# A change to a kernel

A Trainium2 kernel in raw Bass. Each change is traced through the code before it is run; then its result is given, and at the end why.

## The inputs

From the reference program:

~~~python
D_MODEL = 1024
BATCH = 1
SEQ = 256
DEPTH = 2
CHUNK = 64
D_MIX = D_MODEL
D_POOL = D_MIX // 2
POOL_WINDOWS = (2, 4, 8, 16)
N_POOL_GROUPS = len(POOL_WINDOWS)
POOL_GROUP = D_POOL // N_POOL_GROUPS
D_MLSTM = D_MIX - D_POOL
N_MLSTM_HEADS = 4
MLSTM_HEAD_DIM = D_MLSTM // N_MLSTM_HEADS
CONV_WIDTH = 4
D_IN = D_POOL + 4 * D_MLSTM + 2 * N_MLSTM_HEADS
D_FF_DENSE = ((8 * D_MODEL // 3 + 127) // 128) * 128
N_EXPERTS = 8
TOP_K = 2
D_FF_EXPERT = 7 * D_MODEL // 2
N_DENSE_LAYERS = (DEPTH + 1) // 2
N_MOE_LAYERS = DEPTH // 2
ALPHA = (2 * DEPTH) ** 0.25
BETA = (8 * DEPTH) ** -0.25
LN_EPS = 1e-5
kernel_name = "hybrid_pool_mlstm_moe_deepnorm"
_drawn_inputs = setup_inputs
def setup_inputs(seed: int = 0) -> dict:
    key = jax.random.key(seed)
    ks = jax.random.split(key, 24)
    f32 = jnp.float32
    H = N_MLSTM_HEADS
    nrm = lambda k, shape, scale: jax.random.normal(k, shape, f32) * scale
    x = nrm(ks[0], (BATCH, SEQ, D_MODEL), 1.0)
    w_in = nrm(ks[1], (DEPTH, D_MODEL, D_IN), D_MODEL ** -0.5)
    gate_bias0 = jnp.concatenate([jnp.zeros((H,), f32), jnp.linspace(3.0, 6.0, H, dtype=f32)])
    b_gates = gate_bias0[None, :] + nrm(ks[2], (DEPTH, 2 * H), 0.1)
    conv_w = nrm(ks[3], (DEPTH, CONV_WIDTH, 2 * D_MLSTM), CONV_WIDTH ** -0.5)
    conv_b = nrm(ks[4], (DEPTH, 2 * D_MLSTM), 0.02)
    pool_w = nrm(ks[5], (DEPTH, N_POOL_GROUPS, POOL_GROUP, POOL_GROUP), POOL_GROUP ** -0.5)
    pool_scale = 1.0 + nrm(ks[6], (DEPTH, D_POOL), 0.1)
    mlstm_g = 1.0 + nrm(ks[7], (DEPTH, D_MLSTM), 0.1)
    w_out = nrm(ks[8], (DEPTH, D_MIX, D_MODEL), BETA * D_MIX ** -0.5)
    ln1_g = 1.0 + nrm(ks[9], (DEPTH, D_MODEL), 0.05)
    ln1_b = nrm(ks[10], (DEPTH, D_MODEL), 0.02)
    ln2_g = 1.0 + nrm(ks[11], (DEPTH, D_MODEL), 0.05)
    ln2_b = nrm(ks[12], (DEPTH, D_MODEL), 0.02)
    wg_dense = nrm(ks[13], (N_DENSE_LAYERS, D_MODEL, D_FF_DENSE), D_MODEL ** -0.5)
    wu_dense = nrm(ks[14], (N_DENSE_LAYERS, D_MODEL, D_FF_DENSE), D_MODEL ** -0.5)
    wd_dense = nrm(ks[15], (N_DENSE_LAYERS, D_FF_DENSE, D_MODEL), BETA * D_FF_DENSE ** -0.5)
    w_router = nrm(ks[16], (N_MOE_LAYERS, D_MODEL, N_EXPERTS), D_MODEL ** -0.5)
    b_router = nrm(ks[17], (N_MOE_LAYERS, N_EXPERTS), 0.01)
    wg_exp = nrm(ks[18], (N_MOE_LAYERS, N_EXPERTS, D_MODEL, D_FF_EXPERT), D_MODEL ** -0.5)
    wu_exp = nrm(ks[19], (N_MOE_LAYERS, N_EXPERTS, D_MODEL, D_FF_EXPERT), D_MODEL ** -0.5)
    wd_exp = nrm(ks[20], (N_MOE_LAYERS, N_EXPERTS, D_FF_EXPERT, D_MODEL), BETA * D_FF_EXPERT ** -0.5)
    return {"x": x, "w_in": w_in, "b_gates": b_gates, "conv_w": conv_w, "conv_b": conv_b,
            "pool_w": pool_w, "pool_scale": pool_scale, "mlstm_g": mlstm_g, "w_out": w_out,
            "ln1_g": ln1_g, "ln1_b": ln1_b, "ln2_g": ln2_g, "ln2_b": ln2_b,
            "wg_dense": wg_dense, "wu_dense": wu_dense, "wd_dense": wd_dense,
            "w_router": w_router, "b_router": b_router,
            "wg_exp": wg_exp, "wu_exp": wu_exp, "wd_exp": wd_exp}
def setup_inputs(seed=0):
    import zlib
    import numpy as np
    out = dict(_drawn_inputs(seed))
    spreads = {}
    factors = {'conv_b': 8.0, 'b_router': 18.616}
    for name, (base, spread) in spreads.items():
        noise = np.random.default_rng([zlib.crc32(name.encode()), seed]).standard_normal(out[name].shape)
        drawn = base * np.exp(spread * noise) if base else spread * noise
        out[name] = __import__('jax').numpy.asarray(drawn.astype(out[name].dtype))
    for name, factor in factors.items():
        out[name] = (out[name] * factor).astype(out[name].dtype)
    return out
~~~

## The kernel

This version passes the check below. Parts that the changes do not touch are left out, as marked.

~~~python
from contextlib import ExitStack
import numpy as np
import concourse.bass as bass
from concourse import mybir
F32 = mybir.dt.float32
F32R = mybir.dt.float32r
I32 = mybir.dt.int32
ALU = mybir.AluOpType
ACT = mybir.ActivationFunctionType
AX_X = mybir.AxisListType.X
P = 128
T = 256
TT = T // P
D = 1024
DK = D // P
HALF = 512
# ... lines 17 to 29 left out
FBLK = 512
DENSE_BLOCKS = -(-F_DENSE // FBLK)
BLOCK_COLS = (2048, 1536)
EXP_BLOCKS = len(BLOCK_COLS)
QUARTER = tuple(w // 4 for w in BLOCK_COLS)
Q_CHUNKS = tuple(w // P for w in QUARTER)
B_CHUNKS = tuple(4 * n for n in Q_CHUNKS)
assert sum(BLOCK_COLS) == F_EXP
ALPHA = (2 * LAYERS) ** 0.25
# ... lines 39 to 47 stand in the diff
PAIRS = E // 2
CAP_A = ITEM_CAP[0::2]
BANKS_A = [c // SIDE for c in CAP_A]
UNIT = 2048
RAW = 7
HIGH = 4
# ... lines 54 to 57 left out
MIXER_UNITS = len(MIXER_KINDS)
DENSE_CHUNKS = F_DENSE // P
DENSE_LAST = DENSE_CHUNKS - 4 * (DENSE_BLOCKS - 1)
assert DENSE_LAST == 2
EUNIT = 4096
PER_UNIT = 2
DOWN_PER = EUNIT // D
GATE_UNITS = DK // PER_UNIT
DOWN_UNITS = tuple(n // DOWN_PER for n in B_CHUNKS)
# ... lines 67 to 83 left out
AT = {u: n for n, u in enumerate(UNITS)}
EXTRA = [(kind, b, q) for b in range(EXP_BLOCKS) for kind in "gud"
         for q in range(DOWN_UNITS[b] if kind == "d" else GATE_UNITS)]
assert N_UNITS == 2 * PAIRS * ITEM_UNITS and len(EXTRA) == ITEM_UNITS
def turned_a_after(p, b):
    return ("B", "g", 2) if (p, b) == (PAIRS - 1, EXP_BLOCKS - 1) else ("B", "u", 0)
def turned_b_after(p, b):
    return ("B", "u", GATE_UNITS - 1) if (p, b) == (PAIRS - 1, EXP_BLOCKS - 1) else ("A", "d", 0)
DENSE_UNITS = len(DENSE_ORDER)
MIXER_UNIT0 = [0, MIXER_UNITS + DENSE_UNITS]
DENSE_UNIT0 = MIXER_UNITS
MOE_UNIT0 = 2 * MIXER_UNITS + DENSE_UNITS
# ... lines 96 to 99 left out
def dense_unit(kind, b, half=0):
# ... lines 101 to 106 left out
    return ("d", b - 1, 0) if b else ("g", 1, 0)
SCATTER = {("A", "g", 1): (0, 1), ("A", "g", 2): (2, 3)}
ADD = {("A", "g", 2): (0, 1), ("A", "g", 3): (2, 3)}
STEP_SLOTS_MADE, STEP_SLOTS, STEP_PICKS = ("A", "d", 0), ("A", "d", 2), ("A", "d", 3)
GATHER = {("A", "d", 1): 0, ("A", "d", 2): 1, ("B", "d", 0): 2, ("B", "d", 1): 3}
GATHER_B_FIRST = 2
# ... lines 113 to 144 stand in the diff
C_IOTA = C_ONES + T
C_LT = C_IOTA + P
C_INV = C_LT + E * E
C_CE = C_INV + GROUPS * 16
C_RANK = C_CE + E
C_CAP = C_RANK + E
C_BIG = C_CAP + CANDIDATES
C_SEL = C_BIG + E
C_END = C_SEL + HEADS * P
# ... lines 154 to 166 left out
def build(nc, x_rows, x_cols, front, wgu_0, wgu_1, wd_exp, gates_d, pool_d, ln_d, par_d, consts, out):
    with ExitStack() as ctx:
        def sb(name, shape, dt=F32):
            return ctx.enter_context(nc.sbuf_tensor(name, shape, dt))
        def sem(name):
            return ctx.enter_context(nc.semaphore(name))
        with ExitStack() as front_only:
            def ahead_sb(name, shape, dt=F32R):
                return front_only.enter_context(nc.sbuf_tensor(name, shape, dt))
# ... lines 176 to 180 left out
            parts = ahead_sb("parts", [P, 5 * D])
        with ExitStack() as halves:
            ring_fast = [halves.enter_context(nc.sbuf_tensor(f"ring_fast{s}", [P, EUNIT], F32R)) for s in range(RING)]
# ... lines 184 to 189 left out
        cst = sb("cst", [P, C_END])
# ... lines 191 to 195 left out
        with nc.sbuf_tensor("side_fast", [P, GATE_W + GATE_RAW + POOL_W], F32R) as side_fast:
# ... lines 197 to 206 left out
        with nc.sbuf_tensor("arena_fast", [P, ARENA], F32R) as arena_fast:
# ... lines 208 to 282 left out
        eh_lo, eh_hi = (shaped(arena_fast[:, n * 2048:(n + 1) * 2048], [B_CHUNKS[0], P]) for n in range(2))
        xg_hi = shaped(arena_fast[:, 4096:4096 + DK * P], [DK, P])
# ... lines 285 to 303 left out
        key = on_side([E])
# ... lines 305 to 319 left out
        assert at_side[0] <= GATE_W + GATE_RAW + POOL_W
        xg_lo = shaped(side_fast[:, 0:DK * P], [DK, P])
        order_int = sb("order_int", [P, MAX_ITEMS + 3], I32)
        psum = ctx.enter_context(nc.psum_tensor("bank", [P, 8, HALF], F32))
        bank = [psum[:, n, :] for n in range(8)]
        ident = cst[:, C_ID:C_ID + P]
        tri = cst[:, C_TRI:C_TRI + P]
        ones = cst[:, C_ONES:C_ONES + P]
        ones_t = cst[0:HEADS, C_ONES:C_ONES + T]
        iota = cst[:, C_IOTA:C_IOTA + P]
        eps_col = small[:, 1:2]
        landed = [sem(f"landed{n}") for n in range(RAW)]
        fetched = [sem(f"fetched{n}") for n in range(RING)]
# ... lines 333 to 336 left out
        hi_ready, lo_ready, hi_first, lo_first = map(sem, ("hi_ready", "lo_ready", "hi_first", "lo_first"))
        unit_done, chunk_done, turned, dturn, gates_mm, cols_mm, bcast_mm, score_mm, pooly_mm, pv_mm, ht_mm, \
            logit_mm, pos_mm, first_mm, gather_a, gather_b, eturn_a, eturn_b, scat_mm, st_mm, tail_mm = map(sem, (
                "unit_done", "chunk_done", "turned", "dturn", "gates_mm", "cols_mm", "bcast_mm", "score_mm",
                "pooly_mm", "pv_mm", "ht_mm", "logit_mm", "pos_mm", "first_mm", "gather_a", "gather_b", "eturn_a",
                "eturn_b", "scat_mm", "st_mm", "tail_mm"))
        xf_act, xhi_ready, gate_i, gate_e, gate_l, zqk_ready, qk_ready, u_ready, sig_ready, decay_ready, \
            guard_ready, hstd_ready, yhi_ready, std_ready, dsilu, dhi_ready, esilu, eha_ready, ehn_ready, xg_ready, xgn_first, \
            expo_ready, ysa_ready, ysb_ready, scat_ready, u_copied = map(sem, (
                "xf_act", "xhi_ready", "gate_i", "gate_e", "gate_l", "zqk_ready", "qk_ready", "u_ready",
                "sig_ready", "decay_ready", "guard_ready", "hstd_ready", "yhi_ready", "std_ready", "dsilu",
                "dhi_ready", "esilu", "eha_ready", "ehn_ready", "xg_ready", "xgn_first", "expo_ready", "ysa_ready",
# ... lines 349 to 360 stand in the diff
            tokens_ready = map(sem, ("small_ready", "pool_steps", "convp_ready",
                                    "pool_ready", "mask_ready", "tokens_ready"))
        sel_ready, res_ready, routgb_ready, routsum_mm = map(sem, (
            "sel_ready", "res_ready", "routgb_ready", "routsum_mm"))
        ln_last_in, mean_ready, ysa_first, ysb_first, ysx_first, ysx_ready = map(sem, (
            "ln_last_in", "mean_ready", "ysa_first", "ysb_first", "ysx_first", "ysx_ready"))
# ... lines 367 to 382 left out
        GATE_BANKS, UP_BANKS = (2, 6), (3, 7)
        def dense_turn_bank(b, t):
            return bank[GATE_BANKS[t] if b else SUM_BANKS[t][0]]
        Y_PARTS = [(slice(None), slice(0, 2)), (slice(None), slice(2, 4))] + \
                  [(slice(None), slice(GROUPS, 8), slice(t * P, (t + 1) * P)) for t in range(TT)]
# ... lines 388 to 394 left out
        SUM_A, SUM_B = 0, 6
# ... lines 396 to 399 left out
        WORK_A, GATE_B, UP_B = 0, 4, 6
# ... lines 401 to 410 left out
        def chunk_event(l, kind, c):
            if c == (TT if kind == "v" else 4) - 1:
                return unit_done, mixer_unit(l, kind, 1) + 1
            before = {"v": 0, "q": 1, "k": 4, "p": 7, "o": 10}[kind]
            return chunk_done, CHUNKS0[l] + before + c + 1
        def dense_event(kind, b, t):
            if t == TT - 1:
                return unit_done, dense_unit(kind, b, dense_halves(b) - 1) + 1
# ... lines 419 to 423 left out
        def sum_event(s, t, n):
            l = (s - 1) // 2
            if (t, n) == (TT - 1, 1):
                return unit_done, DENSE_UNIT0 + DENSE_UNITS if s == 2 else mixer_unit(l, "w", 3) + 1
# ... lines 428 to 434 left out
        def done(n):
            return MOE_UNIT0 + n + 1
        def landing(n):
            return fetched[SLOT[n]], 16 * (USE[n] + 1)
        def gathered(p, q):
            return 4 * (p - 1) + q + 1, 4 * (p - 1) + q + 2
        def turns_before(p, b):
# ... lines 442 to 451 stand in the diff
        def low_of(n, part, kind, b):
# ... lines 453 to 459 stand in the diff
            s = u % RING
            return fetched[s], j * (16 * len(range(s, ITEM_UNITS, RING))) + 16 * (
                USES[s] + u // RING + 1)
        def turns_extra(j, b, n):
            return j * EXTRA_TURNS + (MAIN_TURNS + FULL // SIDE * b + n)
        def width_of(kind, b):
            return EUNIT if kind == "d" else PER_UNIT * BLOCK_COLS[b]
        block = ctx.enter_context(nc.Block())
        @block.sync
        def _(sp):
# ... lines 470 to 476 left out
            for n in range(4):
                c = slice(n * FBLK, (n + 1) * FBLK)
# ... lines 479 to 486 left out
            sp.dma_start(cst[:], consts).then_inc(consts_in, 16)
# ... lines 488 to 492 left out
            def fetch(s, kind, b, src, landed_at):
                sp.dma_start(ring[s][:, 0:width_of(kind, b)], src).then_inc(landed_at[0], 16)
            def order_at(k):
                return sp.value_load(order_int[0:1, k], min_val=0, max_val=E - 1)
            def ring_free(s):
                if s in (0, 1, 2):
                    sp.wait_ge(lo_ready, MOE_UNIT0 - 5 + 2 * s)
                elif s == 7:
                    sp.wait_ge(unit_done, MOE_UNIT0 - 4)
                elif s in (4, 6):
                    sp.wait_ge(unit_done, MOE_UNIT0 - 1)
                else:
                    sp.wait_ge(unit_done, MOE_UNIT0)
            experts = {(0, "A"): 0}
            for n in LOADS:
# ... lines 508 to 515 left out
                else:
                    sp.wait_ge(unit_done, done(BEFORE[n]))
# ... lines 518 to 520 left out
            with sp.If(0 < n_over):
                with sp.Fori(0, MAX_OVER) as j:
                    with sp.If(j < n_over):
                        e = order_at(bass.ds(j + (E + 2), 1))
                        for u, (kind, b, q) in enumerate(EXTRA):
                            sp.wait_ge(unit_done, done_extra(j, u - RING if u >= RING else -1))
# ... lines 527 to 529 left out
            sp.wait_ge(unit_done, n_over * ITEM_UNITS + (done(N_UNITS) + max(last_use, last_extra)))
# ... lines 531 to 540 left out
        def _(pool):
# ... lines 542 to 552 left out
            def pooling(l, groups):
# ... lines 554 to 557 left out
                for gr in groups:
# ... lines 559 to 571 left out
                    g.tensor_tensor(u[:, 16:], src[:, 16:], u_raw[:, gr, :], ALU.subtract).then_inc(pool_ready, 1)
# ... lines 573 to 616 left out
        def _(act):
            a = nc.scalar
            at_unit = [0]
            def round_hi(n):
# ... lines 621 to 623 left out
                if n >= HIGH:
                    act.wait_ge(unit_done, n - HIGH + 1)
                if n == 0:
                    a.copy(w_hi[:, 0, 3 * FBLK:], raw_of(0)[:, 3 * FBLK:]).then_inc(hi_ready, 1)
                else:
                    a.copy(w_hi[:, n % HIGH, :], raw_of(n)).then_inc(hi_ready, 1)
            def round_first(n):
                act.wait_ge(first_in[n], 16)
                c = slice(n * FBLK, (n + 1) * FBLK)
                a.copy(w_hi[:, 0, c], raw_of(0)[:, c]).then_inc(hi_first, 1)
# ... lines 634 to 655 left out
            def mixer(l):
# ... lines 657 to 670 left out
                def copies(kind, c0):
                    for c in range(4):
                        act.wait_ge(*chunk_event(l, kind, c))
                        a.copy(zqk[:, c0 + c, PAD:], bank[c][:, 0:T]).then_inc(zqk_ready, 1)
# ... lines 675 to 687 left out
                if l == 0:
                    act.wait_ge(consts_in, 16)
                    a.copy(head_sel, cst[0:HEADS, C_SEL:C_SEL + HEADS * P]).then_inc(sel_ready, 1)
# ... lines 691 to 703 left out
                def pool_input(c):
                    act.wait_ge(*chunk_event(l, "p", c))
                    a.copy(u_raw[:, c, :], bank[c][:, 0:T]).then_inc(u_copied, 1)
# ... lines 707 to 722 left out
                def y_round(at_y):
                    a.copy(y_hi[at_y], yT[at_y]).then_inc(yhi_ready, 1)
# ... lines 725 to 745 left out
            def dense():
# ... lines 747 to 752 left out
                def hidden_hi(b, t):
                    n = dense_chunks(b)
                    act.wait_ge(dturn, TT * b + t + 1)
                    if b >= 2:
                        act.wait_ge(unit_done, dense_unit("d", b - 2, 1) + 1)
# ... lines 758 to 807 left out
            act.wait_ge(logit_ready, 1)
            for t in range(TT):
                a.activation(expo[:, t, :], logit[:, t, :], ACT.Exp, bias=top[:, t:t + 1]).then_inc(expo_ready, 1)
            def take_first():
                act.wait_ge(first_mm, 1)
                a.copy(gathered_of(CAP_A[0])[:, 0:4, :].rearrange("p k c -> p (k c)"),
                       bank[FIRST_BANKS[0]][:, 0:4 * CAP_A[0]]).then_inc(xg_ready, 1)
            def take_first_narrow():
                act.wait_ge(gather_b, 1)
                a.copy(xg_n.rearrange("p k c -> p (k c)"), bank[FIRST_B_BANK]).then_inc(xgn_first, 1)
            def take_both(p, q):
                cap = CAP_A[p]
                act.wait_ge(gather_a, gathered(p, q)[0])
                ks = slice(2 * q, 2 * q + 2)
                both = bank[GATHER_BANK][:, 0:2 * (cap + NARROW)].rearrange("p (k c) -> p k c", k=2)
                a.copy(xg_hi[:, ks, :] if p == SPLIT_PAIR else gathered_of(cap)[:, ks, :], both[:, :, 0:cap])
                a.copy(xg_n[:, ks, :], both[:, :, cap:]).then_inc(xg_ready, 1)
            def gate_silu(to, sums):
                a.activation(to, sums, ACT.Silu).then_inc(esilu, 1)
            def hidden_side(p, b, n):
                at_e = hidden_of(CAP_A[p], b).rearrange("p (j c) t -> p c j t", j=4)[:, :, :, n * SIDE:(n + 1) * SIDE]
                a.copy(at_e, bank[WORK_A + n][:, 0:QUARTER[b]].rearrange("p (c j t) -> p c j t", j=4, t=SIDE)) \
                    .then_inc(eha_ready, 1)
            def hidden_full(b, n):
                at_e = hidden_of(FULL, b)[:, n * Q_CHUNKS[b]:(n + 1) * Q_CHUNKS[b], :]
                a.copy(at_e.rearrange("p c t -> p (c t)"), bank[WORK_A + n][:, 0:QUARTER[b]]).then_inc(eha_ready, 1)
            def hidden_high(b, n):
                at_e = eh_hi[:, n * Q_CHUNKS[b]:(n + 1) * Q_CHUNKS[b], :]
                a.copy(at_e.rearrange("p c t -> p (c t)"), bank[WORK_A + n][:, 0:QUARTER[b]]).then_inc(eha_ready, 1)
            def split_high(n):
                if n not in SPLIT_ORDINAL:
# ... lines 839 to 851 stand in the diff
                    if p == SPLIT_PAIR:
                        hidden_high(b, n)
                    else:
                        hidden_side(p, b, n)
            def hidden_narrow(i, b):
                act.wait_ge(eturn_b, i + 1)
                for n in range(2):
                    at_e = eh_n[:, 0:B_CHUNKS[b], :].rearrange("p (h m c) t -> p m c h t", h=2, m=2)[:, n]
                    ins = a.copy(at_e, bank[GATE_B + n][:, 0:QUARTER[b]].rearrange("p (c h t) -> p c h t", h=2, t=NARROW))
                ins.then_inc(ehn_ready, 1)
            def experts():
# ... lines 863 to 868 stand in the diff
                            act.wait_ge(eturn_a, turns_before(p, b))
                        gate_silu(gates_of(BANKS_A[p], b), banks_of(WORK_A, BANKS_A[p], QUARTER[b]))
                    if step == ("B", "g", GATE_UNITS - 1):
                        act.wait_ge(unit_done, done(n))
                        if i:
                            act.wait_ge(eturn_b, i)
                        gate_silu(esg_n[:, :, 0:QUARTER[b]], banks_of(GATE_B, 2, QUARTER[b]))
# ... lines 876 to 881 left out
                    if b == 0 and step == ("A", "d", DOWN_UNITS[b] - 1):
                        act.wait_ge(unit_done, done(n))
                        if CAP_A[p] == FULL:
                            a.copy(shaped(y_a, [2, HALF]), banks_of(SUM_A, 2, HALF)).then_inc(ysa_first, 1)
                        else:
                            a.copy(y_q[:, 0:BANKS_A[p], :], banks_of(SUM_A, BANKS_A[p], D // 4)).then_inc(ysa_first, 1)
                    if b == 0 and step == ("B", "d", DOWN_UNITS[b] - 1):
                        act.wait_ge(unit_done, done(n))
                        a.copy(y_b, bank[SUM_B]).then_inc(ysb_first, 1)
                    if b == 0 and step == STEP_SLOTS:
                        act.wait_ge(st_mm, p + 1)
                        if p:
                            act.wait_ge(scat_mm, 4 * p)
# ... lines 895 to 901 stand in the diff
                for u, (kind, b, q) in enumerate(EXTRA):
                    if kind == "g" and q == GATE_UNITS - 1:
                        act.wait_ge(unit_done, done_extra(j, u))
                        act.wait_ge(eturn_a, turns_extra(j, b, 0))
                        if b == 0:
                            act.wait_ge(scat_mm, 4 * j + 4 * (PAIRS - 1))
                        gate_silu(gates_of(4, b), banks_of(WORK_A, 4, QUARTER[b]))
# ... lines 909 to 912 left out
                    if kind == "d" and b == 0 and q == DOWN_UNITS[b] - 1:
                        act.wait_ge(unit_done, done_extra(j, u))
                        a.copy(shaped(y_x, [2, HALF]), banks_of(SUM_A, 2, HALF)).then_inc(ysx_first, 1)
                act.wait_ge(st_mm, j + (PAIRS + 1))
                a.copy(scat_x, bank[GATHER_BANK][:, 0:T]).then_inc(scat_ready, 1)
# ... lines 918 to 930 left out
        def _(dve):
# ... lines 932 to 934 left out
            def subtract_lo(n):
                if n >= FRONT_UNITS:
                    return
                if n == 0:
                    dve.wait_ge(hi_ready, 1)
                    v.tensor_tensor(w_lo[:, 0, 3 * FBLK:], raw_of(0)[:, 3 * FBLK:],
                                    w_hi[:, 0, 3 * FBLK:].bitcast(F32), ALU.subtract).then_inc(lo_ready, 1)
                    return
                dve.wait_ge(hi_ready, n + 1)
                if n >= SPLIT:
                    dve.wait_ge(unit_done, n - SPLIT + 1)
                v.tensor_tensor(w_lo[:, n % SPLIT, :], raw_of(n), w_hi[:, n % HIGH, :].bitcast(F32),
                                ALU.subtract).then_inc(lo_ready, 1)
# ... lines 948 to 962 left out
            def x_low_half(s, t, n):
                dve.wait_ge(xhi_ready, x_half(s, t, n))
                at_x = (slice(None), slice(4 * n, 4 * n + 4), slice(t * P, (t + 1) * P))
                v.tensor_tensor(x_lo[at_x], xf[:, t, 4 * n:4 * n + 4, :], x_hi[at_x].bitcast(F32),
                                ALU.subtract).then_inc(xlo_ready, 1)
# ... lines 968 to 1120 left out
            def normalise(s, t):
# ... lines 1122 to 1126 left out
                v.tensor_scalar(work[:, t, :], work[:, t, :], mv[:, t, 0:1], rstd[:, t, 1:2],
                                ALU.subtract, ALU.mult).then_inc(xhat_ready, 1)
            def dense():
# ... lines 1130 to 1135 left out
                def hidden_lo(b, t):
# ... lines 1137 to 1139 left out
                    v.tensor_tensor(dh_lo[at_h], dense_turn_bank(b, t)[:, 0:n * P].rearrange("p (j c) -> p j c", c=P),
                                    dh_hi[at_h].bitcast(F32), ALU.subtract).then_inc(dlo_ready, 1)
# ... lines 1142 to 1247 left out
            v.tensor_scalar(chosen.rearrange("p t e -> p (t e)"), rank.rearrange("p t e -> p (t e)"),
                            TOP_K - 0.5, None, ALU.is_lt).then_inc(chosen_ready, 1)
            row_shifted(1)
            dve.wait_ge(chosen_ready, 1)
            st.then(v.tensor_reduce(top, logit, AX_X, ALU.max))
            v.tensor_scalar(top, top, -1.0, None, ALU.mult).then_inc(logit_ready, 1)
# ... lines 1254 to 1346 left out
            def add_scattered(scattered, n, q, sums, first):
                t, half = divmod(q, 2)
                dve.wait_ge(scattered, n)
                c = slice(half * HALF, (half + 1) * HALF)
                if first:
                    v.scalar_tensor_tensor(out=work[:, t, c], in0=tokens[:, t, c], scalar=ALPHA, in1=sums[:, :],
                                           op0=ALU.mult, op1=ALU.add).then_inc(acc_done, 1)
                else:
                    v.tensor_tensor(work[:, t, c], work[:, t, c], sums[:, :], ALU.add).then_inc(acc_done, 1)
            def hidden(gates, sums):
                v.tensor_tensor(gates, gates, sums, ALU.mult).then_inc(eh_ready, 1)
            def hidden_low(b):
                for n in range(4):
                    dve.wait_ge(eha_ready, turns_before(SPLIT_PAIR, b) + n + 1)
                    cs = slice(n * Q_CHUNKS[b], (n + 1) * Q_CHUNKS[b])
                    v.tensor_tensor(eh_lo[:, cs, :].rearrange("p c t -> p (c t)"), bank[WORK_A + n][:, 0:QUARTER[b]],
                                    eh_hi[:, cs, :].rearrange("p c t -> p (c t)").bitcast(F32), ALU.subtract) \
                        .then_inc(elo_ready, 1)
            def gathered_low(q):
                dve.wait_ge(xg_ready, gathered(SPLIT_PAIR, q)[1])
                ks = slice(2 * q, 2 * q + 2)
                both = bank[GATHER_BANK][:, 0:2 * (FULL + NARROW)].rearrange("p (k c) -> p k c", k=2)
                v.tensor_tensor(xg_lo[:, ks, :], both[:, :, 0:FULL], xg_hi[:, ks, :].bitcast(F32), ALU.subtract) \
                    .then_inc(xglo_ready, 1)
            def split_low(n):
                if n not in SPLIT_ORDINAL:
# ... lines 1373 to 1381 stand in the diff
                for g in range(BANKS_A[p]):
                    for j in range(4):
                        ins = v.tensor_copy(y_a[g * SIDE:(g + 1) * SIDE, j * (D // 4):(j + 1) * (D // 4)],
                                            y_q[j * SIDE:(j + 1) * SIDE, g, :])
                ins.then_inc(ya_placed, 1)
            def experts():
# ... lines 1388 to 1393 stand in the diff
                        hidden(gates_of(BANKS_A[p], b), banks_of(WORK_A, BANKS_A[p], QUARTER[b]))
                    if step == ("B", "u", GATE_UNITS - 1):
                        dve.wait_ge(unit_done, done(n))
                        dve.wait_ge(esilu, 2 * i + 2)
                        hidden(esg_n[:, :, 0:QUARTER[b]], banks_of(UP_B, 2, QUARTER[b]))
                    if b == EXP_BLOCKS - 1 and step == ("A", "d", DOWN_UNITS[b] - 1):
                        dve.wait_ge(unit_done, done(n))
                        dve.wait_ge(ysa_first, p + 1)
                        if CAP_A[p] == FULL:
                            two = shaped(y_a, [2, HALF])
                            v.tensor_tensor(two, two, banks_of(SUM_A, 2, HALF), ALU.add).then_inc(ysa_ready, 1)
                            dve.wait_ge(ysa_ready, p + 1)
                            dve.sem_inc(ya_placed, 1)
                        else:
                            v.tensor_tensor(y_q[:, 0:BANKS_A[p], :], y_q[:, 0:BANKS_A[p], :],
                                            banks_of(SUM_A, BANKS_A[p], D // 4), ALU.add).then_inc(ysa_ready, 1)
                            place_sums(p)
                    if b == EXP_BLOCKS - 1 and step == ("B", "d", DOWN_UNITS[b] - 1):
                        dve.wait_ge(unit_done, done(n))
                        dve.wait_ge(ysb_first, p + 1)
                        v.tensor_tensor(y_b, y_b, bank[SUM_B], ALU.add).then_inc(ysb_ready, 1)
                    if b == 0 and p and step in ADD:
                        for at_q in ADD[step]:
                            add_scattered(scat_mm, 4 * (p - 1) + at_q + 1, at_q, bank[SCATTER_BANKS[at_q]], p == 1)
                    if step == turned_a_after(p, b) and p == SPLIT_PAIR:
                        hidden_low(b)
                    if b == EXP_BLOCKS - 1 and p + 1 == SPLIT_PAIR and step in GATHER:
# ... lines 1421 to 1427 stand in the diff
                for t in range(TT):
                    v.tensor_scalar(pick_x[:, t, :], iota, item_cur[:, 0, t:t + 1], None, ALU.is_equal).then_inc(pick_a, 1)
                for u, (kind, b, q) in enumerate(EXTRA):
                    if kind == "u" and q == GATE_UNITS - 1:
                        dve.wait_ge(unit_done, done_extra(j, u))
                        dve.wait_ge(esilu, j * EXP_BLOCKS + (E * EXP_BLOCKS + b + 1))
                        hidden(gates_of(4, b), banks_of(WORK_A, 4, QUARTER[b]))
                dve.wait_ge(unit_done, done_extra(j, ITEM_UNITS - 1))
                dve.wait_ge(ysx_first, j + 1)
                two = shaped(y_x, [2, HALF])
                v.tensor_tensor(two, two, banks_of(SUM_A, 2, HALF), ALU.add).then_inc(ysx_ready, 1)
# ... lines 1439 to 1442 left out
            v.tensor_copy(gathered_of(CAP_A[0])[:, 4:8, :].rearrange("p k c -> p (k c)"),
                          bank[FIRST_BANKS[1]][:, 0:4 * CAP_A[0]]).then_inc(xgfirst_ready, 1)
# ... lines 1445 to 1479 left out
        def _(pe):
            mm = nc.tensor.matmul
# ... lines 1482 to 1484 left out
            def product(psum, left, right, first, last):
                mm(psum, left[0], right[0], start=first, stop=False)
                mm(psum, left[0], right[1], start=False, stop=False)
                return mm(psum, left[1], right[0], start=False, stop=last)
# ... lines 1489 to 1514 left out
            def mixer(l):
                def chunks(kind, half, free=None, cs=range(4)):
                    if 0 in cs:
                        arrived(mixer_unit(l, kind, half))
                    hi, lo = parts_of(mixer_unit(l, kind, half), FBLK)
                    for c in cs:
# ... lines 1521 to 1526 left out
                        if c == 3:
                            last.then_inc(unit_done, 1)
# ... lines 1529 to 1543 left out
                def values(t, halves_):
                    for half in halves_:
                        n = mixer_unit(l, "v", half)
                        if t == 0 and n:
                            arrived(n)
                        tile_arrived(2 * l, t, half)
                        w = parts_of(n, FBLK)
                        for kk in range(4):
                            last = product(bank[t][:, :], x_parts(4 * half + kk, slice(t * P, (t + 1) * P)),
                                           (w[0][:, kk, :], w[1][:, kk, :]), half == 0 and kk == 0,
                                           half == 1 and kk == 3)
                        if t == TT - 1:
                            last.then_inc(unit_done, 1)
                        elif half == 1:
                            last.then_inc(chunk_done, 1)
                        if l and (t, half) == (0, 0):
                            turn(2 * l, 1)
                def first_values():
# ... lines 1562 to 1572 left out
                    last.then_inc(unit_done, 1)
# ... lines 1574 to 1627 left out
                def project(q, t):
                    w = parts_of(mixer_unit(l, "w", q), D)
                    for half in range(2):
# ... lines 1631 to 1635 left out
                        if (t, half) == (TT - 1, 1):
                            last.then_inc(unit_done, 1)
# ... lines 1638 to 1665 left out
            def dense():
                def gate_up(kind, b, half, t):
# ... lines 1668 to 1671 left out
                    hi, lo = parts_of(unit, n)
                    ks = range(DK) if halves_ == 1 else range(4 * half, 4 * half + 4)
                    psum = bank[(GATE_BANKS if kind == "g" else UP_BANKS)[t]][:, 0:n]
# ... lines 1675 to 1678 left out
                    elif half == 0 and b:
                        pe.wait_ge(dlo_ready, TT * (b - 1) + t + 1)
# ... lines 1681 to 1683 left out
                    if t == TT - 1:
                        last.then_inc(unit_done, 1)
# ... lines 1686 to 1693 left out
                def down(b, half, t):
                    unit = dense_unit("d", b, half)
                    pe.wait_ge(dlo_ready, TT * b + t + 1)
                    arrived(unit)
                    w = parts_of(unit, D)
                    for n in range(2):
# ... lines 1700 to 1705 left out
                        if (t, n) == (TT - 1, 1):
                            last.then_inc(unit_done, 1)
# ... lines 1708 to 1734 left out
                            hidden_turn(DENSE_BLOCKS - 1)
            pe.wait_ge(warm_ready, 1)
            for _ in range(13):
                mm(bank[5][:, 0:P], work[:, 0, 0:P], work[:, 0, 0:P], start=True, stop=True)
            mixer(0)
            dense()
# ... lines 1741 to 1750 stand in the diff
                    mm(bank[1][c:c + 32, :], cst[:, c:c + 32], cst[:, 0:HALF], start=True, stop=True)
            pe.wait_ge(chosen_ready, 1)
            mm(bank[0][:, 2 * E:3 * E], tri, chosen[:, 0, :], start=True, stop=True)
            mm(bank[0][:, 3 * E:4 * E], ones, chosen[:, 0, :], start=True, stop=False)
            mm(bank[0][:, 3 * E:4 * E], tri, chosen[:, 1, :], start=False, stop=True).then_inc(pos_mm, 1)
            mm(bank[1][:, 0:E], ones, chosen[:, 0, :], start=True, stop=False)
            mm(bank[1][:, 0:E], ones, chosen[:, 1, :], start=False, stop=True).then_inc(pos_mm, 1)
            for _ in range(3):
                mm(bank[2][:, 0:T], ident, cst[:, 0:T], start=True, stop=True)
            def gather(picks, ks, sums, width):
                for at_k, k in enumerate(ks):
                    for t in range(TT):
                        last = mm(sums[:, at_k * width:(at_k + 1) * width], tokens[:, t, k * P:(k + 1) * P], picks[:, t, :],
                                  start=t == 0, stop=t == TT - 1)
                return last
            def gather_pair(p, q):
# ... lines 1767 to 1770 left out
                else:
                    pe.wait_ge(xg_ready, gathered(p, q - 1)[1])
                    if p == SPLIT_PAIR:
                        pe.wait_ge(xglo_ready, q)
                gather(picks_of(CAP_A[p]), range(2 * q, 2 * q + 2), bank[GATHER_BANK], CAP_A[p] + NARROW).then_inc(gather_a, 1)
            def gather_narrow():
                pe.wait_ge(pick_b, TT)
                gather(picks_of(CAP_A[0])[:, :, CAP_A[0]:], range(DK), bank[FIRST_B_BANK], NARROW).then_inc(gather_b, 1)
            def scatter_wide(q, p, sums, start):
                t, n = divmod(q, 2)
                rows = slice(0, CAP_A[p])
                mm(sums, scat[rows, 0, t * P:(t + 1) * P], y_a[rows, n * HALF:(n + 1) * HALF], start=start, stop=False)
            def scatter_narrow(q, sums):
                t, n = divmod(q, 2)
                rows = slice(n * NARROW, (n + 1) * NARROW)
                return mm(sums, scat[rows, 1, t * P:(t + 1) * P], y_b[rows, :], start=False, stop=True)
            def scatter_tokens(q):
                t, n = divmod(q, 2)
                mm(bank[TAIL_BANKS[q]], ident, work[:, t, n * HALF:(n + 1) * HALF], start=True, stop=False)
            def products_full(w, b, kind, q):
                if kind == "d":
                    for jj in range(DOWN_PER):
                        j = DOWN_PER * q + jj
                        for n in range(2):
                            last = mm(bank[SUM_A + n], hidden_of(FULL, b)[:, j, :], w[:, jj * D + n * HALF:jj * D + (n + 1) * HALF],
                                      start=j == 0, stop=j == B_CHUNKS[b] - 1)
                else:
                    for kk in range(PER_UNIT):
                        k = PER_UNIT * q + kk
                        for n in range(4):
                            c0 = kk * BLOCK_COLS[b] + n * QUARTER[b]
                            last = mm(bank[WORK_A + n][:, 0:QUARTER[b]], gathered_of(FULL)[:, k, :], w[:, c0:c0 + QUARTER[b]],
                                      start=k == 0, stop=k == DK - 1)
# ... lines 1804 to 1825 stand in the diff
                if kind == "d":
                    for jj in range(DOWN_PER):
                        c = DOWN_PER * q + jj
                        for g in range(BANKS_A[p]):
                            left = hidden_of(cap, b)[:, c, g * SIDE:(g + 1) * SIDE]
                            for j in range(4):
                                c0 = jj * D + j * (D // 4)
                                last = mm(bank[SUM_A + g][j * SIDE:(j + 1) * SIDE, 0:D // 4], left, w[:, c0:c0 + D // 4],
                                          start=c == 0, stop=c == B_CHUNKS[b] - 1)
                else:
                    for kk in range(PER_UNIT):
                        k = PER_UNIT * q + kk
                        for g in range(BANKS_A[p]):
                            left = gathered_of(cap)[:, k, g * SIDE:(g + 1) * SIDE]
                            for j in range(4):
                                c0 = kk * BLOCK_COLS[b] + j * QUARTER[b]
                                last = mm(bank[WORK_A + g][j * SIDE:(j + 1) * SIDE, 0:QUARTER[b]], left, w[:, c0:c0 + QUARTER[b]],
                                          start=k == 0, stop=k == DK - 1)
                last.then_inc(unit_done, 1)
            def unit_wide(n, p, b, kind, q):
                if p == SPLIT_PAIR:
                    products_split(n, b, kind, q)
                else:
                    pe.wait_ge(*landing(n))
                    products_sides(ring[SLOT[n]], p, b, kind, q)
            def unit_narrow(n, b, kind, q):
                pe.wait_ge(*landing(n))
                w = ring[SLOT[n]]
# ... lines 1854 to 1868 left out
                last.then_inc(unit_done, 1)
# ... lines 1870 to 1879 left out
            def start_phase(p, b, stream, kind):
                i = EXP_BLOCKS * p + b
                if (stream, kind) == ("A", "g"):
                    if i == 0:
                        pe.wait_ge(xg_ready, 1)
                        pe.wait_ge(xgfirst_ready, 1)
                        pe.wait_ge(count_ready, 1)
                    elif b == 0:
                        pe.wait_ge(xg_ready, gathered(p, 3)[1])
                        if p == SPLIT_PAIR:
                            pe.wait_ge(xglo_ready, 4)
# ... lines 1891 to 1896 left out
                elif (stream, kind) == ("B", "g"):
# ... lines 1898 to 1901 left out
                    if b == 0 and p:
                        pe.wait_ge(acc_done, 4 * p)
                elif (stream, kind) == ("B", "u"):
                    if i:
                        pe.wait_ge(eh_ready, 2 * i)
                    if b:
                        pe.wait_ge(ysb_first, p + 1)
                elif stream == "A":
                    pe.wait_ge(eha_ready, turns_before(p, b) + BANKS_A[p])
                    if p == SPLIT_PAIR:
                        pe.wait_ge(elo_ready, BANKS_A[p] * (b + 1))
                else:
                    pe.wait_ge(ehn_ready, i + 1)
            def experts():
                for n, (p, b, stream, kind, q) in enumerate(UNITS):
# ... lines 1917 to 1924 left out
                    if step == turned_a_after(p, b):
                        pe.wait_ge(eh_ready, 2 * i + 1)
                        turn_a(BANKS_A[p], b)
                    if (p, b) == (PAIRS - 1, EXP_BLOCKS - 1) and step == ("B", "u", GATE_UNITS - 1):
                        pe.wait_ge(acc_done, 4 * (PAIRS - 1))
# ... lines 1930 to 1932 left out
                    if step == turned_b_after(p, b):
                        pe.wait_ge(eh_ready, 2 * i + 2)
# ... lines 1935 to 1937 left out
                    if b == 0 and p and step in SCATTER:
                        if 0 in SCATTER[step]:
                            pe.wait_ge(scat_ready, p)
                            pe.wait_ge(ya_placed, p)
# ... lines 1942 to 1956 left out
                    if (p, b) == (PAIRS - 1, EXP_BLOCKS - 1):
                        if step == ("B", "u", GATE_UNITS - 1):
                            pe.wait_ge(ya_placed, PAIRS)
# ... lines 1960 to 1964 left out
            def extra(j):
# ... lines 1966 to 1970 left out
                for u, (kind, b, q) in enumerate(EXTRA):
# ... lines 1972 to 1976 left out
                    elif q == 0:
                        pe.wait_ge(eh_ready, j * EXP_BLOCKS + (E * EXP_BLOCKS + b + 1))
# ... lines 1979 to 1992 left out
                pe.wait_ge(acc_done, 4 * j + 4 * PAIRS)
# ... lines 1994 to 2088 left out
~~~

## The check

Each version is built for the chip and then run in the instruction-level simulator with its race detector on. The run must end, and the outputs must be finite and agree with the reference within bounds. A version can fail by a data race, a semaphore race, a deadlock, NaN or inf, wrong values, a read of memory that it has not written, or a refusal by the build. The simulator fills memory that was never written with NaN and refuses most reads of bytes that still belong to an earlier tile. The race detector takes semaphore waits and drains, with what follows from them, as order. Queue order serves between TensorE's matmuls and transposes, except in the row-tile case below; on another engine it does not order a compute instruction's write after an earlier compute instruction's read, whatever the distance. It also counts as data races, when nothing orders them, two engines on one PSUM bank and 32-partition quadrant, reads included; two matmuls from different row tiles of one tiling mode into one bank and quadrant; and two Pool instructions in which different Q7 cores both read or both write the same 16 partitions, the cores being counted from each operand's start partition. A wait on an engine's compute instruction covers its earlier compute instructions. Most reads of SBUF or PSUM bytes last written under another tensor's name are refused, padding included.

## Change 1, to the kernel above

~~~diff
--- before.py
+++ after.py
@@ -39,9 +39,9 @@
 EPS = 1e-5
 QK_SCALE = DH ** -0.5
 FULL, NARROW, SIDE = 128, 64, 32
-ITEM_CAP = [96, NARROW, FULL, NARROW, 96, NARROW, 96, NARROW]
-ITEM_RANK = [0, 4, 1, 5, 2, 6, 3, 7]
-SECOND = (0, 4)
+ITEM_CAP = [96, NARROW, 96, NARROW, FULL, NARROW, 96, NARROW]
+ITEM_RANK = [0, 4, 2, 5, 1, 6, 3, 7]
+SECOND = (0, 2)
 CANDIDATES = E + len(SECOND)
 MAX_OVER = 5
 MAX_ITEMS = E + MAX_OVER
@@ -113,32 +113,34 @@
 RING = 9
 def first_units(kind, stream="A"):
     return [AT[0, 0, stream, kind, q] for q in range(GATE_UNITS)]
-FIRST_SLOT = dict(zip(first_units("g") + first_units("u") + first_units("g", "B")[:1], (0, 1, 7, 2, 4, 6, 3, 5, 8)))
+FIRST_SLOT = dict(zip(first_units("g") + first_units("u") + first_units("d"), (0, 1, 7, 2, 4, 6, 3, 5, 8)))
 LOADS = list(FIRST_SLOT) + [n for n in range(N_UNITS) if n not in FIRST_SLOT]
 def raw_place(n):
     return (n + 2) % RAW
 SPLIT_PAIR = CAP_A.index(FULL)
 SPLIT_AT = [n for n, u in enumerate(UNITS) if (u[0], u[2]) == (SPLIT_PAIR, "A")]
 SPLIT_ORDINAL = {n: o for o, n in enumerate(SPLIT_AT)}
-HIGH_PLACES = 2
-SPLIT_AHEAD = 3
+PARTS = 4
+PART = EUNIT // PARTS
+SPLIT_AHEAD = 1
 def place_units():
     slot, use, before, times = {}, {}, {}, [0] * RING
     holds, high = {}, {}
     for n in LOADS:
         if n == SPLIT_AT[0]:
-            for h in range(HIGH_PLACES):
-                s = min((s for s in holds if s not in high), key=lambda r: holds[r])
-                high[s] = holds[s]
-                holds[s] = [m for o, m in enumerate(SPLIT_AT) if o % HIGH_PLACES == h][-1]
+            s = min(holds, key=lambda r: holds[r])
+            high[s] = holds[s]
+            holds[s] = SPLIT_AT[-1]
         s = FIRST_SLOT[n] if n in FIRST_SLOT else min(holds, key=lambda r: holds[r])
         slot[n], before[n], use[n] = s, holds.get(s), times[s]
         times[s] += 1
         holds[s] = n
+        assert before[n] is None or before[n] < n
     return slot, use, before, times, high
-SLOT, USE, BEFORE, USES, HIGH_SLOTS = place_units()
+SLOT, USE, BEFORE, USES, HIGH_SLOT = place_units()
+(HIGH_AT, HIGH_AFTER), = HIGH_SLOT.items()
 assert all(m is None or m < n for n, m in BEFORE.items())
-assert all(SLOT[n] not in HIGH_SLOTS for n in range(SPLIT_AT[0], SPLIT_AT[-1]) if n - SPLIT_AT[0] >= RING or n in SPLIT_ORDINAL)
+assert HIGH_AFTER < SPLIT_AT[0] and all(SLOT[n] != HIGH_AT for n in range(SPLIT_AT[0], SPLIT_AT[-1] + 1))
 LAST_USE = [max(n for n in range(N_UNITS) if SLOT[n] == s) for s in range(RING)]
 LN_SLOT = LAST_USE.index(min(LAST_USE))
 C_ID, C_TRI, C_ONES = 0, 128, 256
@@ -349,12 +351,12 @@
                 "ysb_ready", "scat_ready", "u_copied"))
         warm_ready, xf_dve, xlo_ready, absf_ready, rows_ready, conv_ready, v_ready, cols_ready, arg_ready, w_ready, \
             ypool_ready, vones_ready, hvar_ready, h_ready, ym_ready, ylo_ready, var_ready, xhat_ready, dh_ready, \
-            dlo_ready, logit_ready, chosen_ready, eh_ready, xgfirst_ready, xglo_ready, elo_ready, ya_placed, \
+            dlo_ready, logit_ready, chosen_ready, eh_ready, xgfirst_ready, xglo_ready, elo_ready, part_done, ya_placed, \
             acc_done, out_ready, steps, count_ready, pick_a, pick_b, pickc_ready, cur_ready, order_ready, table_ready = map(sem, (
                 "warm_ready", "xf_dve", "xlo_ready", "absf_ready", "rows_ready", "conv_ready", "v_ready",
                 "cols_ready", "arg_ready", "w_ready", "ypool_ready", "vones_ready", "hvar_ready", "h_ready",
                 "ym_ready", "ylo_ready", "var_ready", "xhat_ready", "dh_ready", "dlo_ready", "logit_ready",
-                "chosen_ready", "eh_ready", "xgfirst_ready", "xglo_ready", "elo_ready", "ya_placed", "acc_done",
+                "chosen_ready", "eh_ready", "xgfirst_ready", "xglo_ready", "elo_ready", "part_done", "ya_placed", "acc_done",
                 "out_ready", "steps", "count_ready", "pick_a", "pick_b", "pickc_ready", "cur_ready",
                 "order_ready", "table_ready"))
         small_ready, pool_steps, convp_ready, pool_ready, mask_ready, \
@@ -442,10 +444,9 @@
             return EXP_BLOCKS * sum(BANKS_A[:p]) + BANKS_A[p] * b
         MAIN_TURNS = EXP_BLOCKS * sum(BANKS_A)
         def part_width(kind, b):
-            return width_of(kind, b) // 2
-        def high_of(o, part, kind, b):
-            s = list(HIGH_SLOTS)[o % HIGH_PLACES]
-            return ring_fast[s][:, part * UNIT:part * UNIT + part_width(kind, b)]
+            return width_of(kind, b) // PARTS
+        def high_of(part, kind, b):
+            return ring_fast[HIGH_AT][:, part * PART:part * PART + part_width(kind, b)]
         def part_of(n, part, kind, b):
             w = part_width(kind, b)
             return ring[SLOT[n]][:, part * w:(part + 1) * w]
@@ -453,7 +454,9 @@
             w = part_width(kind, b)
             return ring_fast[SLOT[n]][:, part * w:(part + 1) * w]
         def part_count(o, part):
-            return MOE_UNIT0 + 2 * o + part + 1
+            return MOE_UNIT0 + PARTS * o + part + 1
+        def part_used(o, part):
+            return (unit_done, done(SPLIT_AT[o])) if part == PARTS - 1 else (part_done, (PARTS - 1) * o + part + 1)
         def done_extra(j, u):
             return j * ITEM_UNITS + (MOE_UNIT0 + N_UNITS + u + 1)
         def landing_extra(j, u):
@@ -839,13 +842,13 @@
                     return
                 o = SPLIT_ORDINAL[n]
                 p, b, stream, kind, q = UNITS[n]
-                if o < HIGH_PLACES:
-                    act.wait_ge(unit_done, done(list(HIGH_SLOTS.values())[o]))
-                else:
-                    act.wait_ge(unit_done, done(SPLIT_AT[o - HIGH_PLACES]))
                 act.wait_ge(*landing(n))
-                for part in range(2):
-                    a.copy(high_of(o, part, kind, b), part_of(n, part, kind, b)).then_inc(hi_ready, 1)
+                if o == 0:
+                    act.wait_ge(unit_done, done(HIGH_AFTER))
+                for part in range(PARTS):
+                    if o:
+                        act.wait_ge(*part_used(o - 1, part))
+                    a.copy(high_of(part, kind, b), part_of(n, part, kind, b)).then_inc(hi_ready, 1)
             def hidden_a(p, b):
                 for n in range(BANKS_A[p]):
                     act.wait_ge(eturn_a, turns_before(p, b) + n + 1)
@@ -863,6 +866,7 @@
                 for n, (p, b, stream, kind, q) in enumerate(UNITS):
                     i, step = EXP_BLOCKS * p + b, (stream, kind, q)
                     last = p == PAIRS - 1
+                    split_high(n + SPLIT_AHEAD)
                     if step == ("A", "g", GATE_UNITS - 1):
                         act.wait_ge(unit_done, done(n))
                         if i:
@@ -895,7 +899,6 @@
                         a.copy(scat.rearrange("p a t -> p (a t)"), bank[GATHER_BANK]).then_inc(scat_ready, 1)
                     if b == EXP_BLOCKS - 1 and step in GATHER and not last:
                         take_both(p + 1, GATHER[step])
-                    split_high(n + SPLIT_AHEAD)
             def extra(j):
                 act.wait_ge(gather_a, j + (4 * (PAIRS - 1) + 1))
                 a.copy(shaped(xg, [2, HALF]), banks_of(FIRST_BANKS[0], 2, HALF)).then_inc(xg_ready, 1)
@@ -1373,9 +1376,9 @@
                     return
                 o = SPLIT_ORDINAL[n]
                 p, b, stream, kind, q = UNITS[n]
-                for part in range(2):
+                for part in range(PARTS):
                     dve.wait_ge(hi_ready, part_count(o, part))
-                    v.tensor_tensor(low_of(n, part, kind, b), part_of(n, part, kind, b), high_of(o, part, kind, b).bitcast(F32), ALU.subtract) \
+                    v.tensor_tensor(low_of(n, part, kind, b), part_of(n, part, kind, b), high_of(part, kind, b).bitcast(F32), ALU.subtract) \
                         .then_inc(lo_ready, 1)
             def place_sums(p):
                 dve.wait_ge(ysa_ready, p + 1)
@@ -1388,6 +1391,7 @@
                 for n, (p, b, stream, kind, q) in enumerate(UNITS):
                     i, step = EXP_BLOCKS * p + b, (stream, kind, q)
                     last = p == PAIRS - 1
+                    split_low(n + SPLIT_AHEAD)
                     if step == ("A", "u", GATE_UNITS - 1):
                         dve.wait_ge(unit_done, done(n))
                         dve.wait_ge(esilu, 2 * i + 1)
@@ -1421,7 +1425,6 @@
                         gathered_low(GATHER[step])
                     if b == 0:
                         build(p, step, last)
-                    split_low(n + SPLIT_AHEAD)
             def extra(j):
                 v.tensor_copy(item_cur[:, 0:1, :], item_tab[:, bass.ds(j + E, 1), :]).then_inc(cur_ready, 1)
                 dve.wait_ge(cur_ready, j + 1)
@@ -1741,10 +1744,10 @@
             mixer(1)
             def unread(n, psum):
                 for _ in range(n):
-                    mm(psum, parts[:, 0:P], parts[:, 0:HALF], start=True, stop=True)
-            unread(3, bank[1])
+                    mm(psum[:, 0:T], ident, cst[:, 0:T], start=True, stop=True)
+            unread(2, bank[1])
             turn(3, 1)
-            unread(3, bank[1])
+            unread(2, bank[1])
             logits(1, range(DK))
             for _ in range(3):
                 for c in range(0, P, 32):
@@ -1804,22 +1807,23 @@
                 last.then_inc(unit_done, 1)
             def products_split(n, b, kind, q):
                 o = SPLIT_ORDINAL[n]
-                for part in range(2):
+                for part in range(PARTS):
                     pe.wait_ge(lo_ready, part_count(o, part))
-                    hi, lo = high_of(o, part, kind, b), low_of(n, part, kind, b)
+                    hi, lo = high_of(part, kind, b), low_of(n, part, kind, b)
                     if kind == "d":
-                        for jj in range(DOWN_PER // 2):
-                            j = DOWN_PER * q + DOWN_PER // 2 * part + jj
-                            for m in range(2):
-                                c = slice(jj * D + m * HALF, jj * D + (m + 1) * HALF)
-                                last = product(bank[SUM_A + m], (eh_hi[:, j, :], eh_lo[:, j, :]), (hi[:, c], lo[:, c]),
-                                               j == 0, j == B_CHUNKS[b] - 1)
+                        j = DOWN_PER * q + part
+                        for m in range(2):
+                            c = slice(m * HALF, (m + 1) * HALF)
+                            last = product(bank[SUM_A + m], (eh_hi[:, j, :], eh_lo[:, j, :]), (hi[:, c], lo[:, c]),
+                                           j == 0, j == B_CHUNKS[b] - 1)
                     else:
-                        k = PER_UNIT * q + part
-                        for m in range(4):
+                        k = PER_UNIT * q + part // 2
+                        for m in range(2):
                             c = slice(m * QUARTER[b], (m + 1) * QUARTER[b])
-                            last = product(bank[WORK_A + m][:, 0:QUARTER[b]], (xg_hi[:, k, :], xg_lo[:, k, :]),
+                            last = product(bank[WORK_A + part % 2 * 2 + m][:, 0:QUARTER[b]], (xg_hi[:, k, :], xg_lo[:, k, :]),
                                            (hi[:, c], lo[:, c]), k == 0, k == DK - 1)
+                    if part < PARTS - 1:
+                        last.then_inc(part_done, 1)
                 last.then_inc(unit_done, 1)
             def products_sides(w, p, b, kind, q):
                 cap = CAP_A[p]
~~~

### Trace

1. The diff, hunk by hunk.
   - `ITEM_CAP`, `ITEM_RANK`, `SECOND`: positions 2 and 4 swap.
   - `FIRST_SLOT`: the ninth early load becomes A d 0 (slot 8).
   - `HIGH_PLACES` goes, `PARTS = 4` and `SPLIT_AHEAD = 1` come in, and one ring slot is reserved for high parts.
   - New semaphore `part_done`.
   - `part_width`, `high_of`, `part_count`, `part_used`.
   - `split_high` and `split_low` work in four parts and are called at the top of an iteration.
   - `unread` reads `cst` instead of `parts`, into `bank[1][:, 0:T]`.
   - `products_split` works in four parts.

2. Capacities. `CAP_A` becomes [96, 96, 128, 96], so `SPLIT_PAIR` = 2 and `BANKS_A` = [3, 3, 4, 3]. Is rank still tied to the same capacity? Before: position 2 had rank 1 with 128, position 4 rank 2 with 96. After: position 4 has rank 1 with 128, position 2 rank 2 with 96. Read as positions, `SECOND` was ranks 0 and 2 and still is. Its use and the host tables are in lines left out. The swap is consistent as positions.

3. Derived counts. `turns_before(2, b)` = 2·6 + 4b, and `MAIN_TURNS` stays 26. `hidden_low` waits on `turns_before(SPLIT_PAIR, b) + n + 1`, so it follows the move. PE asks `elo_ready` for 4(b+1), and DVE gives four per block. `gathered_low` runs when p+1 = 2 and waits on `gathered(SPLIT_PAIR, q)[1]`; PE asks `xglo_ready` for q, then 4. All are met.

4. Slot placement. Nine loads go first; the rest replace the slot that holds the smallest unit. Could a load wait on a unit behind it? The asserts `before[n] < n` and `m < n` stop the build's Python if so. In either phase order of the first block, A d 0 sits in slot 8 and the other eight slots rotate until it becomes smallest. Later loads wait on a unit about eight or nine back. In steady state at `SPLIT_AT[0]` = S, the reserved slot held S−9, and unit S takes the slot of S−8. The reserved slot is marked as holding `SPLIT_AT[-1]`, so its next load waits for that unit. No load overwrites high parts early.

5. Early A d 0. Who else used slot 8? `ring_free(8)` waits for `MOE_UNIT0` units. The old B g 0 was for a stream-B expert whose number is not the constant `experts = {(0, "A"): 0}`, so it could start later. Could the load now overtake a reader of front memory? The printed late reader was `unread`, on `parts`; it now reads `ident` and `cst`. The other front allocations are left out; slots 3 and 5 already use the same wait. The printed readers are clear.

6. `unread`. `ident` is [128, 128] F32, moving `cst[:, 0:T]` is 256 columns, and the output is 256 F32 columns, 1 KiB of one bank. The same operands appear in `mm(bank[2][:, 0:T], ident, cst[:, 0:T], ...)`. The bank and its position on the PE queue stay as before, with fewer bytes written. Nothing printed consumes these results.

7. Part shapes. Block 0 gate: 4096/4 = 1024 columns. Block 1 gate: 3072/4 = 768. Down: 1024. `high_of` starts at part·1024, last at 3072, end 4096, inside the slot. In a block 1 gate unit, part 3 covers columns 2304:3072, that is kk = 1, quarters 2 and 3. The matmul takes k = 2q + 3//2 = 2q+1 and banks `WORK_A + 2 + m`: matched. A down part is one row group of 1024, j = 4q+part, two 512 halves: matched. Start flags: at k = 0, part 0 opens banks 0 and 1, part 1 opens 2 and 3; each group opens once.

8. Counts. ACT gives four `hi_ready` and DVE four `lo_ready` per unit; `part_count(o, part)` = M + 4o + part + 1, with M = `MOE_UNIT0`. For o = 0: M+1 to M+4. The split pair has 8+8+4+3 = 23 units, so o = 22 part 3 is M+92. `part_done` rises three per unit: part 0 of o = 1 waits for 1, part 2 for 3, and part 3 waits on `unit_done`. For o = 22 part 0 the wait is 3·21+1 = 64, the first part of unit 21. The increment is on the part's last matmul; the Trainium skill's TensorE page says matmuls complete in program order, so the earlier reads are covered.

9. Reuse of high parts. ACT writes part 0 of unit o after PE has read part 0 of o−1. Did DVE read it too? PE's read waited on `lo_ready`, incremented by DVE's subtraction, so the order follows. For o = 0, `done(HIGH_AFTER)` covers the previous PE reader. The subtraction writes over the raw part in place, after `hi_ready` shows that ACT's copy has read it. Landing is waited by ACT and reaches DVE through `hi_ready`.

10. Deadlock. ACT at the top of iteration n waits for PE parts of unit n in order to split n+1. Does PE's unit n need ACT or DVE work from later in iteration n? Its own split was done at the top of n−1. A u needs the silu from the A g 3 iteration, earlier. A d needs `hidden_a` and `hidden_low` from `("B", "u", 0)`, three units before. A g 0 of pair 2 needs `take_both` and `gathered_low` from the previous pair's d steps. B u needs `eh_ready` 2i and `ysb_first`, earlier again. Scatter at A g 1 asks `scat_ready` and `ya_placed` of the former pair.

11. Middle trip: A d 1 in pair 2, block 1. ACT splits A d 2 part by part as PE consumes A d 1, then waits for the gather. PE's printed gather wait is on the previous quarter, taken in an earlier iteration. DVE waits only for `hi_ready` of A d 2, which ACT gives without DVE's later work. The slot transposes are in left-out PE lines; their makers at `("A", "d", 0)` precede `("A", "d", 2)`. No printed cycle.

12. First and last trips. At n = S−1 nothing split is in flight, and `part_used` is skipped for o = 0. At n = `SPLIT_AT[-1]` the next unit is not split and both helpers return. `part_done` stands at the same place in the names and strings.

13. Aliases. `xg_lo`, `xg_hi`, `eh_lo` and `eh_hi` become live one pair later. The transition is again a 96-wide pair into the split pair and back, with the same waits. Side-buffer neighbours are left out.

14. Weighing. No fault follows from the printed lines. The riskiest new access is ACT's overwrite of a high part while PE works on that unit; `act.wait_ge(*part_used(o - 1, part))` closes it. Residual risk is in the hidden use of `SECOND`, front memory under slot 8, and hidden PE waits. The forecast is a pass.

Verdict before the run: it passes the check (chance of passing: 80 in 100).

### Result

The version passed the check. It also gave the right result on a Trainium2 chip.

## Why change 1 passed

A near version failed with a data race:

~~~text
RaceCondition: Single-core race (core 0)
WRITE(ring8) without proper synchronization with prior op READ(parts) which is PE instruction #2175, but this WRITE is only synchronized with PE instructions through #2161. The current op is SDMA packets on HWDGE queue of SP (qSPDynamicHW) engines 0,1,2,3,4,5,6,7,8,9,10,11,12,13,14,15 (#78 on engine 0).
Prior Instruction I-6521 :  PE Matmult out=[dt.float32@bank_set+512:[[4096, 128], [1, 512]]] in=[dt.float32r@parts_set:[[5120, 128], [1, 512]], dt.float32r@parts_set:[[5120, 128], [1, 128]]] start_tensor_calc=True stop_tensor_calc=True tile_size=(128, 128) tile_position=(0, 0) 
[cut]
~~~

From that version to this one:

~~~diff
--- before.py
+++ after.py
@@ -1745,8 +1745,8 @@
             def unread(n, psum):
                 for _ in range(n):
-                    mm(psum, parts[:, 0:P], parts[:, 0:HALF], start=True, stop=True)
-            unread(3, bank[1])
+                    mm(psum[:, 0:T], ident, cst[:, 0:T], start=True, stop=True)
+            unread(2, bank[1])
             turn(3, 1)
-            unread(3, bank[1])
+            unread(2, bank[1])
             logits(1, range(DK))
             for _ in range(3):
~~~

The easiest place to break was the early load. `FIRST_SLOT` now gives slot 8 to A d 0, and `ring_free(8)` takes the `else` branch, `sp.wait_ge(unit_done, MOE_UNIT0)`. The `unread` matmuls are issued after `mixer(1)` and increment nothing, so that wait cannot cover them.

The near version's message shows the result. The write of `ring8` is ordered with PE only through #2161, while PE #2175 reads `parts`: 128 columns as weights and 512 as the moving operand, into `bank_set+512`, which is `bank[1]`. This is the form of `mm(psum, parts[:, 0:P], parts[:, 0:HALF], ...)`. #2175 is likely in the second group, after `turn(3, 1)`.

In this version the line is `mm(psum[:, 0:T], ident, cst[:, 0:T], start=True, stop=True)`. Both operands lie in `cst`, allocated separately by `sb`, so no printed reader of `parts` remains behind the wait.

The kernel before the change kept `unread` on `parts` safely. Its slot 8 held B g 0, and `experts` knows only `(0, "A")` in advance. Its load likely waited for the order table, which follows later PE work; those lines are left out. The deciding rule comes from the check and the message: a DMA write needs a semaphore path from the last PE reader.

The part rotation is held by `act.wait_ge(*part_used(o - 1, part))`; its removal was not run.

The trace in hindsight. The forecast was right. Step 5 decided it, with step 6: it asked whether the slot 8 load could overtake `unread` on `parts`, and found the new operands in `cst`. Step 14 nevertheless named the high-part overwrite as the riskiest access.
The counts 26, 23, M+92 and 64 recompute, as do columns 2304:3072.
Step 10's "three units before" is loose: the turn at A d 0 needs `eh_ready` from B u 3, so B u 0 stands at least four units before A d 0, with three or more between; the exact order of `UNITS` is left out. Step 11's trip is A d 1, quarter 0; the printed `xg_ready` wait uses `q - 1`, so its sentence on the previous quarter does not fit this trip, and the earlier branch is left out. Its slot remark belongs to `b == 0`, not block 1.
The pass settles the doubts on `SECOND`, slot 8 and hidden PE waits for the tested inputs.

To carry over. When a change lets a DMA fill a ring slot earlier, list the matmuls issued after the unit its wait names, including ones whose results nobody reads, and check that none reads memory the slot overlays.
